# A change to a kernel

A Trainium2 kernel in raw Bass. Each change is traced through the code before it is run; then its result is given, and at the end why.

## The inputs

From the reference program:

~~~python
D_MODEL = 1024
BATCH = 1
SEQ = 1024
DEPTH = 1
GRID_W = 64
CTX_LEN = 256
A_HEAD_DIM = 64
A_HEADS = D_MODEL // A_HEAD_DIM
A_WIDTH = A_HEADS * A_HEAD_DIM
A_DECAY_LORA = 64
A_ICLR_LORA = 64
A_CONV = 3
R_QK_DIM = 256
R_HEADS = D_MODEL // R_QK_DIM
R_V_DIM = 2 * R_QK_DIM
R_QK_WIDTH = R_HEADS * R_QK_DIM
R_V_WIDTH = R_HEADS * R_V_DIM
R_CHUNK = 128
ROPE_BASE = 10000.0
NORM_EPS = 1e-6
A_GN_EPS = 64e-5
R_GN_EPS = 1e-5
L2_EPS = 1e-12
IN_SIZES = (3 * A_WIDTH, A_WIDTH, 2 * A_DECAY_LORA, 2 * A_ICLR_LORA,
            R_QK_WIDTH, R_QK_WIDTH, R_V_WIDTH, R_V_WIDTH, D_MODEL, D_MODEL)
N_IN = sum(IN_SIZES)
_first_inputs = first_inputs
_narrow_inputs = first_inputs
MIX_WIDTH = D_MODEL
ATTN_HEADS = 4
QK_HEAD_DIM = 64
V_HEAD_DIM = 2 * QK_HEAD_DIM
ATTN_WIDTH = ATTN_HEADS * V_HEAD_DIM
QK_WIDTH = ATTN_HEADS * 2 * QK_HEAD_DIM
ROT_DIM = QK_HEAD_DIM // 4
ROPE_THETA = 500000.0
QBLOCK = 128
RNN_WIDTH = MIX_WIDTH - ATTN_WIDTH
RNN_HEADS = 8
RNN_CONV_WIDTH = 4
def setup_inputs(seed=0):
    out = dict(first_inputs(seed))
    for name, value in second_inputs(seed + 1).items():
        if name != "x":
            out[name + "_2"] = value
    return out
def setup_inputs(seed=0):
    import zlib
    import numpy as np
    out = dict(_drawn_inputs(seed))
    spreads = {}
    factors = {}
    for name, (base, spread) in spreads.items():
        noise = np.random.default_rng([zlib.crc32(name.encode()), seed]).standard_normal(out[name].shape)
        drawn = base * np.exp(spread * noise) if base else spread * noise
        out[name] = jnp.asarray(drawn.astype(out[name].dtype))
    for name, factor in factors.items():
        out[name] = (out[name] * factor).astype(out[name].dtype)
    return out
~~~

## The kernel

This version passes the check below. Parts that the changes do not touch are left out, as marked.

~~~python
from contextlib import ExitStack
import numpy as np
import concourse.bass as bass
from concourse import mybir
F32 = mybir.dt.float32
F32R = mybir.dt.float32r
I32 = mybir.dt.int32
ALU = mybir.AluOpType
ACT = mybir.ActivationFunctionType
AX = mybir.AxisListType
P = 128
D = 1024
T = 1024
TC = 256
TA = T + TC
# ... lines 16 to 37 left out
    def done(self, ins):
        self.n += 1
        ins.then_inc(self.sem, 1)
        return ins
    def wait(self, back=0):
        self.eng.wait_ge(self.sem, self.it * self.per + (self.base + self.n - back))
def rep(ap, n):
    return ap.unsqueeze(1).to_broadcast([ap.shape[0], n, ap.shape[1]])
# ... lines 46 to 51 left out
class Ring:
# ... lines 53 to 80 left out
    def split_hi(self, act, l):
# ... lines 82 to 84 left out
        self.nc.scalar.activation(self.hl[:, n % NBUF, 0], raw, ACT.Copy).then_inc(self.hi_done, 1)
    def split_lo(self, dve, l):
# ... lines 87 to 89 left out
        self.nc.vector.tensor_tensor(lo, self.buf[:, (self.base + l) % NBUF], hi.bitcast(F32), ALU.subtract).then_inc(self.cut, 1)
    def split_first(self, eng, scalar):
# ... lines 92 to 94 left out
        if scalar:
            self.landed(eng, 0, 0, 0)
            self.nc.scalar.activation(hi, raw, ACT.Copy).then_inc(self.hi_done, 1)
        else:
            eng.wait_ge(self.hi_done, n + 1)
            self.nc.vector.tensor_tensor(lo, raw, hi.bitcast(F32), ALU.subtract).then_inc(self.cut, 1)
    def part_hi(self, act, k):
# ... lines 102 to 105 left out
        done = self.hi_part if k != self.order[-1] else self.hi_done
        self.nc.scalar.activation(self.hl[:, n % NBUF, 0, part], self.buf[:, base % NBUF, part], ACT.Copy).then_inc(done, 1)
    def part_lo(self, dve, k):
# ... lines 109 to 114 left out
        else:
            dve.wait_ge(self.hi_done, n + 1)
            self.nc.vector.tensor_tensor(lo, self.buf[:, base % NBUF, part], hi.bitcast(F32), ALU.subtract).then_inc(self.cut, 1)
# ... lines 118 to 129 left out
    mm = nc.tensor.matmul(dst, a[0], b[0], start=start, stop=False)
# ... lines 131 to 136 left out
class Modulate:
# ... lines 138 to 148 left out
    def lo(self, dve, k, base):
        dve.wait_ge(self.cut.hi_ready, base + k + 1)
        self.nc.vector.tensor_tensor(self.hl[1][:, k], self.u[k], self.hl[0][:, k].bitcast(F32), ALU.subtract).then_inc(self.cut.lo_ready, 1)
def norm_inputs(nc, G, ring, xT, ada_w, w_first, u, uhl):
    MS, MT, CA, SP, SQ = 16, 24, 2 * HALF, TA // 2, TA // 4
    with ExitStack() as ctx:
        sb = lambda n, s: ctx.enter_context(nc.sbuf_tensor(n, s, F32))
# ... lines 156 to 164 left out
        ps = ctx.enter_context(nc.psum_tensor("ps_norm", [P, 8, HALF], F32))
# ... lines 166 to 173 left out
        with nc.Block() as block:
            @block.sync
            def _(sp):
# ... lines 177 to 192 left out
            def _(pool):
                nc.gpsimd.memset(ones[:], 1.0).then_inc(ones_set, 1)
            @block.scalar
            def _(act):
# ... lines 197 to 211 left out
                nc.scalar.activation(lines[0], ps[:, 4], ACT.Copy).then_inc(line_out, 1)
# ... lines 213 to 216 left out
                nc.scalar.activation(lines[1], ps[:, 5, 0:CH], ACT.Copy).then_inc(line_out, 1)
            @block.tensor
            def _(pe):
# ... lines 220 to 247 left out
            def _(dve):
# ... lines 249 to 283 left out
UNITS = [(i, part) for i in range(KT) for part in range(3)]
# ... lines 285 to 293 left out
def load_pair0(nc, sp, G, X):
    t, into = pair0(G), G["pre"]["b_in"]
    for x in range(2):
        sp.dma_start(t["K"][x], X["K"][0, x]).then_inc(into, 16)
        sp.dma_start(t["AC"][x], X["AR"][0, x, :, 8:10, 0]).then_inc(into, 16)
        sp.dma_start(t["B"][x], X["B"][0, x]).then_inc(into, 16)
    sp.dma_start(t["V"], X["V"][0]).then_inc(into, 16)
def project(nc, G, ring, u, uhl, w_in, w_rv, w_lora, proj, v_tok, X):
# ... lines 302 to 313 left out
    def kind(j):
# ... lines 315 to 338 left out
    with ExitStack() as ctx:
        sb = lambda n, s: ctx.enter_context(nc.sbuf_tensor("pr_" + n, s, F32))
        sem = lambda n: ctx.enter_context(nc.semaphore("pr_" + n))
        par, epsv, cst = G["par"], G["eps"], G["cst"]
        K = lambda n: cst[:, CST[n] * P:(CST[n] + 1) * P]
        PC = lambda n, i: par[:, COL[n] + i:COL[n] + i + 1]
        ps = ctx.enter_context(nc.psum_tensor("pr_ps", [P, 8, HALF], F32))
# ... lines 346 to 349 left out
        AR = [area((5 + 2 * x) * HALF, 4, 2, P) for x in range(2)]
# ... lines 351 to 361 left out
        def names(part):
            x = part < 2
            pe = ["w0", "w1", "a0", "a1", "kk"] + (["bon"] if x else [])
            act = ["tk", "tv"] + (["tr"] if x else []) + ["w0", "w1", "lw0", "lw1", "sq", "a0", "a1", "kkln", "kkr", "dm0", "eA0"] + \
                (["eR0"] if x else []) + ["eB0", "dm1", "eA1"] + (["eR1"] if x else []) + ["eB1", "f0", "f1"] + (["bonA"] if x else [])
            dve = ["ck1", "ck", "cv1", "cv"] + (["cr1", "cr"] if x else [])
            for d in range(2):
                dve += [f"{e}{d}" for e in ("L", "mid", "c", "cm")]
            dve += ["kk"] + (["sum"] if x else []) + ["A0"] + (["R0"] if x else []) + ["kd0", "K0", "b0", "B0", "A1"] + \
                (["R1"] if x else []) + ["kd1", "K1", "b1", "B1"] + (["bon1", "bon", "bonv"] if x else [])
            return {"pe": pe, "act": act, "dve": dve}
# ... lines 373 to 376 left out
        last = lambda n: "bonv" if UNITS[n][1] < 2 else "B1"
        x_units = lambda n: sum(UNITS[a][1] < 2 for a in range(n))
        with nc.Block() as block:
            @block.sync
            def _(sp):
# ... lines 382 to 409 left out
                def store_v(n):
# ... lines 411 to 413 left out
                    sp.dma_start(X["V"][i, :, t0:t0 + w], v_[:, 0:w]).then_inc(out_v, 16)
                def store_x(n, x):
# ... lines 416 to 418 left out
                    if part < 2:
                        sp.dma_start(X["AR"][i, x, :, t0 // P:(t0 + w) // P], AR[x][:]).then_inc(out_x[x], 16)
                    else:
                        sp.dma_start(X["AR"][i, x, :, t0 // P:(t0 + w) // P, 0], AR[x][:, 0:2, 0]).then_inc(out_x[x], 16)
                    sp.dma_start(X["B"][i, x, :, t0:t0 + w], cB[x][:, 0:w]).then_inc(out_x[x], 16)
                    sp.dma_start(X["K"][i, x, :, t0:t0 + w], mK[x][:, 0:w]).then_inc(out_x[x], 16)
                def store_bon(n):
# ... lines 426 to 428 left out
                    sp.dma_start(X["bonv"][i, :, t0:t0 + w], bon[:]).then_inc(out_bon, 16)
# ... lines 430 to 459 left out
            def _(pool):
# ... lines 461 to 464 left out
            def _(pe):
                mmul = nc.tensor.matmul
# ... lines 467 to 495 left out
                def heads(bank, src, w):
                    return mmul(ps[:, bank, 0:w], K("heads64"), src[:, 0:w], start=True, stop=True)
# ... lines 498 to 532 left out
            def _(act):
                A = nc.scalar.activation
                def take(j):
# ... lines 536 to 546 left out
                    if kinds[j] == "copy":
                        A(dst, src, ACT.Copy).then_inc(taken[0], 1)
# ... lines 549 to 621 left out
            def _(dve):
# ... lines 623 to 733 left out
                V.tensor_copy(by(chunk[:]), rep(K("chunk"), 4)).then_inc(der_ready, 1)
# ... lines 735 to 747 left out
class Marks:
    def __init__(self, nc, ctx, name, names):
        self.sem = ctx.enter_context(nc.semaphore(name)) if ctx is not None else nc.alloc_semaphore(name)
        self.names = names
        self.at = {n: k + 1 for k, n in enumerate(names)}
        assert len(self.at) == len(names)
        self.n = 0
        self.i = 0
    def start(self, i=0):
        assert self.n % len(self.names) == 0
        self.i = i
    def done(self, ins, name):
        assert self.names[self.n % len(self.names)] == name, (self.names[self.n % len(self.names)], name)
        self.n += 1
        ins.then_inc(self.sem, 1)
    def wait(self, eng, i, name):
        eng.wait_ge(self.sem, i * len(self.names) + self.at[name])
CST = {n: k for k, n in enumerate(
# ... lines 766 to 783 left out
LEVELS = 7
def rwkv(nc, G, proj, Xd, oa, v_tok, rope):
    with nc.cleanup_on_exit(), ExitStack() as ctx:
        sb = lambda n, s, d=F32: ctx.enter_context(nc.sbuf_tensor("b_" + n, s, d))
        sem = lambda n: nc.alloc_semaphore("b_" + n)
        cst, par = G["cst"], G["par"]
        K = lambda n: cst[:, CST[n] * P:(CST[n] + 1) * P]
        PC = lambda n, i: par[:, COL[n] + i:COL[n] + i + 1]
        AR = [[sb(f"AR{x}{b}", [P, 2, 2, P]) for x in range(2)] for b in range(2)]
        even = pair0(G)
        AC = [even["AC"], [sb(f"AC{x}", [P, 2, P])[:] for x in range(2)]]
        Bt = [even["B"], [sb(f"Bt{x}", [P, TA])[:] for x in range(2)]]
        Kt = [even["K"], [sb(f"Kt{x}", [P, TA])[:] for x in range(2)]]
        Vv = [even["V"], sb("V", [P, TA])[:]]
# ... lines 798 to 801 left out
        tri = two_sets("tri", [P, 4, P])
        MB = two_sets("MB", [P, 4, P + 64])
        MrkT = two_sets("MrkT", [P, 4, P])
# ... lines 805 to 814 stand in the diff
        MakT = [sb(f"MakT{x}", [P, 4, P]) for x in range(2)]
        C0 = [sb(f"C0{x}", [P, 4, P]) for x in range(2)]
        WN = [sb(f"WN{x}", [P, 4, 2, 64]) for x in range(2)]
# ... lines 818 to 820 left out
        S = [sb(f"S{x}", [P, 2, 64]) for x in range(2)]
        ps = ctx.enter_context(nc.psum_tensor("b_ps", [P, 8, HALF], F32))
        bank = lambda x, b: ps[:, 4 * x + b]
# ... lines 824 to 848 stand in the diff
        pool_t = Marks(nc, None, "b_pool_tail", ["osq", "o3", "o4"])
        data_in, fin_in, stored = [G["pre"]["b_in"], sem("data_in1")], sem("fin_in"), sem("stored")
        q_in = [sem(f"q_in{b}") for b in range(2)]
# ... lines 852 to 854 left out
        before = lambda i, n: (i, n - 1) if n else (i - 1, 4)
        after = lambda i, n: ((i, n + 1) if n < 4 else (i + 1, 0)) if (i, n) != UNITS_B[-1] else None
        par_of = lambda i, n: (5 * i + n) % 2
# ... lines 858 to 861 left out
        with nc.Block() as block:
            @block.sync
            def _(sp):
                def load(i):
# ... lines 866 to 869 left out
                    if i:
                        for x in range(2):
                            sp.dma_start(AC[b][x], Xd["AR"][i, x, :, 8:10, 0]).then_inc(data_in[b], 16)
                            sp.dma_start(Bt[b][x], Xd["B"][i, x]).then_inc(data_in[b], 16)
                            sp.dma_start(Kt[b][x], Xd["K"][i, x]).then_inc(data_in[b], 16)
# ... lines 875 to 916 left out
            def _(pool):
                tt, ts = nc.gpsimd.tensor_tensor, nc.gpsimd.tensor_scalar
                def front(i, n):
# ... lines 920 to 927 stand in the diff
                def square(i):
                    t = o[i % 2]
                    dve_t.wait(pool, i, "omu")
                    pool_t.done(tt(osq[:], t[:], t[:], ALU.mult), "osq")
                def finish(i):
# ... lines 933 to 935 left out
                    pool_t.done(tt(t[:], t[:], bonv[:], ALU.add), "o3")
# ... lines 937 to 948 left out
            def _(act):
# ... lines 950 to 955 left out
                def keys_out(i, n, x):
                    e = par_of(i, n)
                    F[x]["pe"].wait(act, i, f"{n}.T1")
                    for c in range(2):
                        F[x]["act"].done(A(KV[x][e][:, c].rearrange("p (h t) c -> p h t c", h=2), by_head(bank(x, 1)[:, 256 * c:256 * c + 256]), ACT.Copy), f"{n}.{'KV'[c]}tok")
                def pairs_out(i, n, x):
                    e = par_of(i, n)
                    F[x]["pe"].wait(act, i, f"{n}.T0")
                    F[x]["act"].done(A(AM[x][e][:, :, 0].rearrange("p (h t) c -> p h t c", h=2), by_head(bank(x, 0)[:, 0:256]), ACT.Copy), f"{n}.Atok")
# ... lines 965 to 980 stand in the diff
                def out(i, n, x):
                    B[x]["pe"].wait(act, i, f"{n}.O1")
                    if i >= 2:
                        act.wait_ge(stored, 16 * (i - 1))
                    B[x]["act"].done(A(o[i % 2][:, at(x, n) * P:(at(x, n) + 2) * P], bank(x, 3)[:, 0:256], ACT.Copy), f"{n}.O")
                for x in range(2):
                    keys_out(0, 0, x)
# ... lines 988 to 999 stand in the diff
                    for x in range(2):
                        y_out(i, n, x, last)
                    for x in range(2):
                        if nxt:
                            pairs_out(*nxt, x)
                        solved(i, n, x)
                    if n == 1 and i:
                        tail(i - 1)
# ... lines 1008 to 1013 stand in the diff
                dve_t.wait(act, HP - 1, "omu")
                pool_t.done(A(osq[:], o[(HP - 1) % 2][:], ACT.Square), "osq")
                A(warm[:], G["eps"][:, 0:1], ACT.Ln)
                tail(HP - 1)
            @block.tensor
            def _(pe):
                mmul = nc.tensor.matmul
# ... lines 1021 to 1032 left out
                def turn_kv(i, n, x):
                    cols = lambda t: slice((at(x, n) + t) * P, (at(x, n) + t + 1) * P)
                    i_, n_ = before(i, n)
                    if n == 0:
                        pe.wait_ge(data_in[i % 2], 16 * 7 * (i // 2 + 1))
# ... lines 1038 to 1044 stand in the diff
                        mm = tp(bank(x, 1)[:, (2 + t) * P:(3 + t) * P], Vv[i % 2][:, cols(t)], K("ident"))
                    F[x]["pe"].done(mm, f"{n}.T1")
                def turn_ab(i, n, x):
                    cols = lambda t: slice((at(x, n) + t) * P, (at(x, n) + t + 1) * P)
                    i_, n_ = before(i, n)
                    if i_ >= 0:
                        L[x]["dve"].wait(pe, i_, f"{n_}.G{last}")
# ... lines 1052 to 1065 left out
                def gram_b(i, n, x):
                    F[x]["act"].wait(pe, i, f"{n}.Btok")
                    F[x]["pe"].done(gram(i, n, x, Bt), f"{n}.gB")
                def gram_k(i, n, x):
                    F[x]["dve"].wait(pe, i, f"{n}.MrbT" if n else f"{n}.tri")
                    F[x]["pe"].done(gram(i, n, x, Kt), f"{n}.gK")
# ... lines 1072 to 1080 stand in the diff
                    F[x]["pe"].done(mm, f"{n}.MakV")
                def quad(bk, lhsT, rhs):
# ... lines 1083 to 1118 stand in the diff
                            for x in range(2):
                                B[x]["dve"].wait(pe, i, "0.QT")
                            variance(i - 1)
                def solve(i, n, x):
                    i_, n_ = before(i, n)
                    L[x]["act"].wait(pe, i, f"{n}.Y{last}")
                    F[x]["pool"].wait(pe, i, f"{n}.AMr")
                    if i_ >= 0:
                        if n_ == 0:
                            B[x]["dve"].wait(pe, i_, "0.QT")
                        else:
                            B[x]["act" if n_ <= 2 else "dve"].wait(pe, i_, f"{n_}.O")
                    if n < 2 and i:
                        dve_t.wait(pe, i - 1, "omu" if n == 0 else "ovar")
                    B[x]["pe"].done(quad(bank(x, 3), Y[x], Rr[x]), f"{n}.C0")
                def product(i, n, x):
                    B[x]["act"].wait(pe, i, f"{n}.C0")
# ... lines 1136 to 1142 stand in the diff
                    B[x]["dve"].wait(pe, i, f"{n}.nY")
                    for t in range(2):
                        for h in range(2):
                            q = 2 * h + t
                            mm = mmul(bank(x, 3)[64 * h:64 * h + 64, t * 192 + f0:(t + 1) * 192], Wt[x][:, q], MB[x][e][:, q, f0:192], start=True, stop=True)
# ... lines 1148 to 1153 left out
                def state_local(i, n, x, k):
                    e, t = par_of(i, n), tile(n, x, k)
                    if k == 0:
                        if n:
                            B[x]["dve"].wait(pe, i, f"{n - 1}.S1")
                    else:
                        B[x]["dve"].wait(pe, i, f"{n}.S0")
# ... lines 1161 to 1179 left out
                def out_carried(i, n, x, k):
                    s = (2 * n + k) % 2
                    if not passes(n, k):
                        B[x]["dve"].wait(pe, i, f"{n}.S0")
# ... lines 1184 to 1190 left out
                                step(i, n, x, k)
                pe.wait_ge(set_up, 8)
                for step in (turn_kv, turn_ab, gram_b, gram_k, start):
# ... lines 1194 to 1200 stand in the diff
                    if nxt:
                        turn_kv(*nxt, 0)
                        turn_kv(*nxt, 1)
                    for x in range(2):
                        y_next(i, n, x, last)
                        if nxt:
                            turn_ab(*nxt, x)
                    solve(i, n, 0)
                    solve(i, n, 1)
                    if nxt:
                        gram_b(*nxt, 0)
                        gram_b(*nxt, 1)
                    product(i, n, 0)
                    product(i, n, 1)
                    if nxt:
                        gram_k(*nxt, 0)
                        gram_k(*nxt, 1)
                    refine(i, n, 0)
                    refine(i, n, 1)
# ... lines 1220 to 1227 stand in the diff
                        states(i, n, k)
                mean(HP - 1)
                variance(HP - 1)
            @block.vector
            def _(dve):
                V = nc.vector
                dm = G["dm"]
                V.tensor_copy(ident_r[:], K("ident")).then_inc(set_up, 1)
                for x in range(2):
                    V.tensor_copy(tri[x][0][:], rep(K("ident"), 4)).then_inc(set_up, 1)
                    V.tensor_copy(tri[x][1][:], rep(K("ident"), 4)).then_inc(set_up, 1)
# ... lines 1239 to 1264 left out
                def masks_b(i, n, x):
                    e = par_of(i, n)
                    F[x]["pe"].wait(dve, i, f"{n}.gB")
                    F[x]["dve"].done(V.copy_predicated(tri[x][e][:], rep(strict[x].bitcast(I32), 4), two(x, 0)), f"{n}.tri")
                    if n:
                        F[x]["dve"].done(V.tensor_tensor(MB[x][e][:, :, 0:P], two(x, 1), rep(incl[x], 4), ALU.mult), f"{n}.MrbT")
                def masks_k(i, n, x):
                    e = par_of(i, n)
                    F[x]["pe"].wait(dve, i, f"{n}.gK")
                    F[x]["dve"].done(V.tensor_tensor(MakT[x][:], two(x, 0), rep(strict[x], 4), ALU.mult), f"{n}.MakT")
# ... lines 1275 to 1285 stand in the diff
                    B[x]["dve"].done(V.scalar_tensor_tensor(nY[x], heads(x, 3)[:, :, 64:P], -1.0, C0[x][:, :, 64:P], ALU.mult, ALU.subtract), f"{n}.nY")
                def passed(i, n, x):
                    B[x]["pe"].wait(dve, i, f"{n}.GQ")
                    two_ = bank(x, 3)[:, 0:384].rearrange("p (t f) -> p t f", t=2)
                    if n:
                        B[x]["dve"].done(V.tensor_tensor(GT[x][:], AR[slot(i, n)][x][:, :, 1], two_[:, :, 0:P], ALU.subtract), f"{n}.GT")
                    B[x]["dve"].done(V.tensor_tensor(QT[x][:], K("ident64").rearrange("p (t f) -> p t f", t=2), two_[:, :, P:192], ALU.subtract), f"{n}.QT")
# ... lines 1293 to 1323 left out
                        else:
                            dve.wait_ge(rot_step, 2 * (piece - 4) + y + 1)
                            V.tensor_tensor(t, t, sw, ALU.add)
# ... lines 1327 to 1342 stand in the diff
                            turn(4 * (n - 2) + m - 2)
                    if nxt:
                        for x in range(2):
                            masks_b(*nxt, x)
                    for x in range(2):
                        residual(i, n, x)
                    if nxt:
                        for x in range(2):
                            masks_k(*nxt, x)
# ... lines 1352 to 1359 stand in the diff
                        for x in range(2):
                            state(i, n, x, k)
                    if n > 2:
# ... lines 1363 to 1398 left out
def retention(nc, G, ring, proj, v_tok, rope, oa, orr, w_next):
    NH = R_HEADS
    BWD = [9, 8, 7, 6, 5, 4, 3, 2, 1]
    with nc.cleanup_on_exit(), ExitStack() as ctx:
        sb = lambda n, s: ctx.enter_context(nc.sbuf_tensor("c_" + n, s, F32))
        sem = lambda n: nc.alloc_semaphore("c_" + n)
        cst, par, epsv = G["cst"], G["par"], G["eps"]
        K = lambda n: cst[:, CST[n] * P:(CST[n] + 1) * P]
# ... lines 1407 to 1423 left out
        ps = ctx.enter_context(nc.psum_tensor("c_ps", [P, 8, HALF], F32))
# ... lines 1425 to 1442 left out
        with nc.Block() as block:
            @block.sync
            def _(sp):
# ... lines 1446 to 1482 left out
            def _(pool):
# ... lines 1484 to 1497 left out
            def _(act):
# ... lines 1499 to 1501 left out
                for x, n in enumerate(("rest", "row")):
                    A(kd[:, x], lg[:, x], ACT.Exp, scale=K(n)[:, 0:1]).then_inc(col_ready, 1)
                    A(cd[:, x], lg[:, x], ACT.Exp, scale=float(P)).then_inc(col_ready, 1)
                def keys(i, g):
# ... lines 1506 to 1511 left out
                    A(two(KF), ps[:, 7], ACT.Copy, scale=kd[:, 0, i:i + 1]).then_inc(kd_done, 1)
                def late(i, t):
                    act.wait_ge(ob_done, ob_at(i, t))
                    A(ob[:, t], ps[:, 4 + t % 2], ACT.Copy).then_inc(ob_out, 1)
# ... lines 1516 to 1534 left out
                for x, n in ((1, "down"), (0, "up")):
                    for i in range(NH):
                        A(qd[:, x, i], K(n), ACT.Exp, scale=lg[:, x, i:i + 1]).then_inc(qd_ready, 1)
                keys(0, 3)
                for x, n in enumerate(("ahead", "behind")):
                    for i in range(NH):
                        A(decay[:, 4 * x + i], K(n), ACT.Exp, scale=lg[:, x, i:i + 1]).then_inc(ex_ready, 1)
# ... lines 1542 to 1561 left out
            def _(pe):
                mmul = nc.tensor.matmul
# ... lines 1564 to 1671 left out
            def _(dve):
# ... lines 1673 to 1678 left out
                def masks():
                    dve.wait_ge(ex_ready, 2 * NH)
                    for x, n in enumerate(("from", "upto")):
                        part = decay[:, 4 * x:4 * x + 4]
                        V.scalar_tensor_tensor(part, part, 1.0 / 16, rep(K(n), NH), ALU.mult, ALU.mult).then_inc(dt_step, 1)
# ... lines 1684 to 1700 left out
                def weigh(Q, x, done, i, free):
# ... lines 1702 to 1707 left out
                    V.tensor_tensor(tiles(Q[:]), tiles(q[i % 2][:]), rep(qd[:, x, i], 16), ALU.mult).then_inc(done, 1)
# ... lines 1709 to 1795 left out
class Cut:
# ... lines 1797 to 1799 left out
    def hi(self, hl, k, src):
        self.nc.scalar.activation(hl[0][:, k], src, ACT.Copy).then_inc(self.hi_ready, 1)
    def lo(self, dve, hl, k, src, n=None):
        dve.wait_ge(self.hi_ready, self.base + (k if n is None else n) + 1)
        self.nc.vector.tensor_tensor(hl[1][:, k], src, hl[0][:, k].bitcast(F32), ALU.subtract).then_inc(self.lo_ready, 1)
    def wait(self, eng, tiles):
        eng.wait_ge(self.lo_ready, self.base + tiles)
# ... lines 1807 to 1824 left out
def mix(nc, G, ring, oa, orr, w_a, w_r, w_o, gates, xT, w2, w_v2, a1, qk, v, xg, x2, rope, table, mask, mask_dram):
# ... lines 1826 to 1828 left out
    with ExitStack() as ctx:
        sem = lambda n: ctx.enter_context(nc.semaphore(f"mx_{n}"))
        sb = lambda n, s, d=F32: ctx.enter_context(nc.sbuf_tensor(f"mx_{n}", s, d))
# ... lines 1832 to 1857 left out
        ps = ctx.enter_context(nc.psum_tensor("mx_ps", [P, 8, HALF], F32))
# ... lines 1859 to 1866 left out
        with nc.Block() as block:
            @block.sync
            def _(sp):
# ... lines 1870 to 1884 left out
            def _(pool):
# ... lines 1886 to 1916 left out
            def _(act):
# ... lines 1918 to 1941 left out
                for m in range(KT):
# ... lines 1943 to 1945 left out
                    A(hp(0, m), other[:, m], ACT.Copy, scale=fw[:, m:m + 1]).then_inc(cut.hi_ready, 1)
# ... lines 1947 to 1952 left out
                A(sums, ps[:, 7], ACT.Copy).then_inc(root, 1)
# ... lines 1954 to 1993 left out
            def _(pe):
# ... lines 1995 to 2082 left out
            def _(dve):
# ... lines 2084 to 2086 left out
                def lo_y(k):
                    dve.wait_ge(cut.hi_ready, cut.base + HK * RP + k + 1)
                    V.scalar_tensor_tensor(hp(1, k), other[:, k], fw[:, k:k + 1], hp(0, k).bitcast(F32), ALU.mult, ALU.subtract).then_inc(cut.lo_ready, 1)
# ... lines 2090 to 2189 left out
def attend(nc, G, ring, qk, v, mask, w_a, w_x, xr, gr, cat, w_next):
    LAM0 = 0.8 - 0.6
    with nc.cleanup_on_exit(), ExitStack() as ctx:
        sem = lambda m: nc.alloc_semaphore(f"at_{m}")
        sb = lambda n, s, d=F32: ctx.enter_context(nc.sbuf_tensor("at_" + n, s, d))
# ... lines 2195 to 2205 left out
        ra, ix, aa, a2, tt = (sb(n, [P, T]) for n in ("ra", "ix", "aa", "a2", "tt"))
        y = sb("y", [P, 2, T])
        hb, l0, l1 = sb("hb", [P, 4, RT]), sb("l0", [P, 2, RT]), sb("l1", [P, RT])
        ps = ctx.enter_context(nc.psum_tensor("at_ps", [P, 8, HALF], F32))
        par = G["par"]
        K = lambda n: G["cst"][:, CST[n] * P:(CST[n] + 1) * P]
# ... lines 2212 to 2221 left out
        S = ps[:, 0:4].rearrange("p (c b) f -> p c (b f)", c=2)
# ... lines 2223 to 2225 left out
        with nc.Block() as block:
            @block.sync
            def _(sp):
# ... lines 2229 to 2237 left out
            def _(pool):
# ... lines 2239 to 2244 left out
            def _(pe):
                pe.wait_ge(lstep, 1)
                nc.tensor.matmul(ps[:, 7, 0:2], K("heads64"), lp[:], start=True, stop=True).then_inc(lam_s, 1)
# ... lines 2248 to 2320 left out
            def _(act):
# ... lines 2322 to 2336 left out
                def turn_out(n):
# ... lines 2338 to 2341 left out
                    A(aT[:, n % 2].rearrange("p a b -> p (a b)")[:, 0:w], TR[:, 0:w], ACT.Copy).then_inc(aT_ready, 1)
                def take(n):
# ... lines 2344 to 2347 left out
                    A(raw[:, h % 2, t], ps[:, 6 + n % 2, 0:P], ACT.Copy).then_inc(taken, 1)
# ... lines 2349 to 2358 left out
                def end(h):
# ... lines 2360 to 2363 left out
                    A(out[:, h % 2, HALF:T], flat_at(h, 1), ACT.Copy, scale=sub_w[:]).then_inc(head_out, 1)
# ... lines 2365 to 2385 left out
                def bend(k):
                    if k:
                        act.wait_ge(u_ready, 2 * k)
                    A(tt[:], ra[:], ACT.Tanh, scale=l1[:, k:k + 1], bias=l1[:, k:k + 1]).then_inc(tn, 1)
                def rise(k):
                    act.wait_ge(m_ready, k + 1)
                    A(tt[:], tt[:], ACT.Sqrt, scale=0.25).then_inc(rt, 1)
# ... lines 2393 to 2425 left out
            def _(dve):
# ... lines 2427 to 2430 left out
                V.tensor_copy(id_r[:], K("ident")).then_inc(rounded, 1)
# ... lines 2432 to 2452 left out
                def peak(n, c):
# ... lines 2454 to 2457 left out
                    V.tensor_reduce(nb[:, n % 2, c:c + 1], S[:, c, 0:w], AX.X, ALU.min).then_inc(nb_ready, 1)
# ... lines 2459 to 2499 left out
                def spare(k):
                    dve.wait_ge(tn, k + 1)
                    dve.wait_ge(ex2, k + 1)
                    V.scalar_tensor_tensor(tt[:], a2[:], 1.0, tt[:], ALU.add, ALU.mult).then_inc(m_ready, 1)
                def enter(k):
                    dve.wait_ge(rt, k + 1)
                    dve.wait_ge(u_ready, 2 * k + 1)
                    V.tensor_tensor(ix[:], ix[:], tt[:], ALU.mult).then_inc(u_ready, 1)
# ... lines 2508 to 2548 left out
def out_up(nc, G, ring, cat, w_o, x2, w_up, w_down, xb, ff, out):
# ... lines 2550 to 2553 left out
    with ExitStack() as ctx:
        sem = lambda n: ctx.enter_context(nc.semaphore(f"ou_{n}"))
        sb = lambda n, s, d=F32: ctx.enter_context(nc.sbuf_tensor(f"ou_{n}", s, d))
# ... lines 2557 to 2567 left out
        up_made, up_taken, padded, step, convolved, gelu, done = (
            sem(m) for m in ("up_made", "up_taken", "padded", "step", "convolved", "gelu", "done"))
        stored = [sem("stored0"), sem("stored1")]
        d_in, d_made, d_taken, d_stored = [sem("d_in0"), sem("d_in1")], sem("d_made"), sem("d_taken"), sem("d_stored")
        ps = ctx.enter_context(nc.psum_tensor("ou_ps", [P, 8, HALF], F32))
# ... lines 2573 to 2582 left out
        with nc.Block() as block:
            @block.sync
            def _(sp):
# ... lines 2586 to 2610 left out
            def _(pool):
# ... lines 2612 to 2630 left out
            def _(act):
# ... lines 2632 to 2636 left out
                for m in range(KT):
                    if m % 4 == 0:
                        ring.split_hi(act, m // 4 + 1)
                    if m % 2 == 0:
                        k = m // 2
                        src = source(act, HK + k)
                        A(a1[:, 0, k], src, ACT.Copy, scale=par[:, rw + k:rw + k + 1]).then_inc(cut.hi_ready, 1)
# ... lines 2644 to 2647 left out
                A(r_sums, ps[:, 7], ACT.Copy).then_inc(r_root, 1)
# ... lines 2649 to 2653 left out
                for m in range(KT):
# ... lines 2655 to 2657 left out
                    A(hp(0, m), xb[:, m], ACT.Copy, scale=par[:, n2 + m:n2 + m + 1]).then_inc(cut.hi_ready, 1)
# ... lines 2659 to 2663 left out
                A(sums, ps[:, 7], ACT.Copy).then_inc(root, 1)
# ... lines 2665 to 2692 left out
            def _(pe):
# ... lines 2694 to 2801 left out
            def _(dve):
                V = nc.vector
                def lo_r(k):
                    dve.wait_ge(cut.hi_ready, cut.base + HK + k + 1)
                    V.scalar_tensor_tensor(a1[:, 1, k], source(None, HK + k), par[:, rw + k:rw + k + 1], a1[:, 0, k].bitcast(F32),
                                           ALU.mult, ALU.subtract).then_inc(cut.lo_ready, 1)
                def lo_x(k):
                    dve.wait_ge(cut.hi_ready, cut.base + HK * RP + k + 1)
                    V.scalar_tensor_tensor(hp(1, k), xb[:, k], par[:, n2 + k:n2 + k + 1], hp(0, k).bitcast(F32), ALU.mult, ALU.subtract).then_inc(cut.lo_ready, 1)
# ... lines 2811 to 2895 left out
def build(nc, din, out):
    with ExitStack() as ctx:
        sb = lambda n, s: ctx.enter_context(nc.sbuf_tensor(n, s, F32))
        G = {"par": sb("par", [P, N_PAR]), "ones": sb("ones", [P, P]), "mod": sb("mod", [P, 24, 2]),
             "eps": sb("eps", [P, 8]), "cst": sb("cst", [P, len(CST) * P]), "par_dram": din["par"], "cst_dram": din["cst"]}
        dram = lambda n, s: nc.dram_tensor(n, s, F32, kind=SCRATCH).ap()
# ... lines 2902 to 2905 left out
        X = {"AR": dram("ar", [KT, 2, P, TA // P, 2, P]), "B": dram("bt", [KT, 2, P, TA]), "K": dram("kt", [KT, 2, P, TA]),
# ... lines 2907 to 3010 left out
~~~

## The check

Each version is built for the chip and then run in the instruction-level simulator with its race detector on. The run must end, and the outputs must be finite and agree with the reference within bounds. A version can fail by a data race, a semaphore race, a deadlock, NaN or inf, wrong values, a read of memory that it has not written, or a refusal by the build. The simulator fills memory that was never written with NaN and refuses most reads of bytes that still belong to an earlier tile.

## Change 1, to the kernel above

~~~diff
--- before.py
+++ after.py
@@ -805,10 +805,9 @@
         AM = two_sets("AM", [P, 4, 2, 64])
         KV = two_sets("KV", [P, 2, 4, 64])
         Mr = [sb(f"Mr{x}", [P, 4, P], F32R) for x in range(2)]
-        X = [sb(f"X{x}", [P, 4, P], F32R) for x in range(2)]
-        Y0 = [sb(f"Y0{x}", [P, 4, P], F32R) for x in range(2)]
-        Y = [sb(f"Y{x}", [P, 4, P], F32R) for x in range(2)]
-        Gs = [sb(f"G{x}", [P, 4, P], F32R) for x in range(2)]
+        EY = [sb(f"EY{x}", [P, 4, 2, P], F32R) for x in range(2)]
+        E, Y = [t[:, :, 0] for t in EY], [t[:, :, 1] for t in EY]
+        Gs = [[sb(f"G{x}{b}", [P, 4, P], F32R) for b in range(2)] for x in range(2)]
         Rr = [sb(f"Rr{x}", [P, 4, P], F32R) for x in range(2)]
         ident_r = sb("ident_r", [P, P], F32R)
         warm = sb("warm", [P, 1])
@@ -824,25 +823,27 @@
         heads = lambda x, b: ps[:, 4 * x + b].rearrange("p (q f) -> p q f", q=4)
         by_head = lambda t: t.rearrange("p (t h c) -> p h t c", t=2, h=2)
         spare = lambda h: bank(h, 3)
-        lev = range(1, LEVELS)
+        both = lambda x: ps[:, 4 * x + 1:4 * x + 3].rearrange("p b (q a f) -> p (b q) a f", q=2, a=2)
         last = LEVELS - 1
-        def front_names(n):
+        def front_names(n, x):
             xs = n > 0
-            return {"pe": ["T1", "T0", "gB", "gK", "XT", "MakV"], "act": ["Ktok", "Vtok", "Atok", "Btok", "X0", "AMv"],
-                    "dve": ["tri", "MrbT", "MakT", "MrkT"] if xs else ["tri", "MakT"], "pool": ["Y0", "Mr", "AMr"]}
-        def level_names(n):
-            xy = sum(([f"X{m}", f"Y{m}"] if m < last else [f"Y{m}"] for m in lev), [])
-            return {"pe": sum(([f"G{m}", f"X{m}", f"Y{m}"] if m < last else [f"G{m}", f"Y{m}"] for m in lev), []),
-                    "act": xy, "dve": [f"G{m}" for m in lev]}
-        def back_names(n):
+            return {"pe": ["T1", "T0", "gB", "gK", "XT", "MakV"], "act": ["Ktok", "Vtok", "Atok", "Btok", "AMv"],
+                    "dve": ["tri", "MrbT", "MakT", "MrkT"] if xs else ["tri", "MakT"], "pool": ["Mr", "Y0", "AMr"]}
+        on_dve = lambda x, m: x == 1 and m in (1, 3)
+        def level_names(n, x):
+            return {"pe": ["F0", "E0"] + sum(([f"F{m}", f"EY{m}"] for m in range(1, 5)), []) + ["F5", "Y5", "Y6"],
+                    "act": ["E0"] + sum(([f"E{m}"] + ([] if on_dve(x, m) else [f"Y{m}"]) for m in range(1, 5)), []) + ["Y5", "Y6"],
+                    "dve": ["G0", "G1"] + sum(([f"G{m}"] + ([f"Y{m - 1}"] if on_dve(x, m - 1) else []) for m in range(2, LEVELS)), [])}
+        def back_names(n, x):
             xs = n > 0
             return {"pe": ["C0", "MC", "XR", "GQ", "Z0"] + (["O0"] if xs else []) + (["Z1"] if n < 4 else []) + (["O1"] if xs else []),
                     "act": ["C0"] + (["O"] if n in (1, 2) else []),
                     "dve": ["R", "W", "nY"] + (["GT"] if xs else []) + ["QT", "S0"] + (["S1"] if n < 4 else []) + (["O"] if n > 2 else [])}
         def marks(kind, names):
-            return [{e: Marks(nc, None, f"b_{e}_{kind}{x}", sum(([f"{n}.{q}" for q in names(n)[e]] for n in range(5)), []))
-                     for e in names(0)} for x in range(2)]
+            return [{e: Marks(nc, None, f"b_{e}_{kind}{x}", sum(([f"{n}.{q}" for q in names(n, x)[e]] for n in range(5)), []))
+                     for e in ("pe", "act", "dve", "pool") if e in names(0, x)} for x in range(2)]
         F, L, B = marks("front", front_names), marks("level", level_names), marks("back", back_names)
+        y_mark = lambda x, m: L[x]["dve" if on_dve(x, m) else "act"]
         pe_t = Marks(nc, None, "b_pe_tail", ["mu", "var"])
         act_t = Marks(nc, None, "b_act_tail", ["oln", "or"])
         dve_t = Marks(nc, None, "b_dve_tail", ["omu0", "omu", "ovar0", "ovar", "on", "oaff"])
@@ -920,8 +921,12 @@
                     e = par_of(i, n)
                     for x in range(2):
                         F[x]["dve"].wait(pool, i, f"{n}.tri")
-                        F[x]["pool"].done(tt(Y0[x][:], tri[x][e][:], rep(K("lev0"), 4), ALU.mult), f"{n}.Y0")
                         F[x]["pool"].done(ts(Mr[x][:], tri[x][e][:], 1.0, None, ALU.mult), f"{n}.Mr")
+                    for x in range(2):
+                        i_, n_ = before(i, n)
+                        if i_ >= 0:
+                            B[x]["pe"].wait(pool, i_, f"{n_}.XR")
+                        F[x]["pool"].done(tt(Y[x], tri[x][e][:], rep(K("lev0"), 4), ALU.mult), f"{n}.Y0")
                     for x in range(2):
                         F[x]["act"].wait(pool, i, f"{n}.AMv")
                         F[x]["pool"].done(ts(Rr[x][:], AM[x][e][:].rearrange("p q a c -> p q (a c)"), 1.0, None, ALU.mult), f"{n}.AMr")
@@ -965,16 +970,19 @@
                     F[x]["act"].done(A(MB[x][e][:, :, P:P + 64].rearrange("p (h t) c -> p h t c", h=2), by_head(bank(x, 0)[:, 256:512]), ACT.Copy), f"{n}.Btok")
                 def start_out(i, n, x):
                     e = par_of(i, n)
-                    F[x]["pe"].wait(act, i, f"{n}.XT")
-                    F[x]["act"].done(A(X[x][:], heads(x, 1), ACT.Copy), f"{n}.X0")
                     F[x]["pe"].wait(act, i, f"{n}.MakV")
                     F[x]["act"].done(A(AM[x][e][:, :, 1], bank(x, 0)[:, 0:256].rearrange("p (q c) -> p q c", q=4), ACT.Copy), f"{n}.AMv")
-                def x_out(i, n, x, m):
-                    L[x]["pe"].wait(act, i, f"{n}.X{m}")
-                    L[x]["act"].done(A(X[x][:], heads(x, 1), ACT.Copy), f"{n}.X{m}")
+                def e_first(i, n, x):
+                    L[x]["pe"].wait(act, i, f"{n}.E0")
+                    L[x]["act"].done(A(E[x], heads(x, 1), ACT.Copy), f"{n}.E0")
+                def ey_out(i, n, x, m):
+                    L[x]["pe"].wait(act, i, f"{n}.EY{m}")
+                    L[x]["act"].done(A(E[x], both(x)[:, :, 0], ACT.Copy), f"{n}.E{m}")
+                    if not on_dve(x, m):
+                        L[x]["act"].done(A(Y[x], both(x)[:, :, 1], ACT.Copy), f"{n}.Y{m}")
                 def y_out(i, n, x, m):
                     L[x]["pe"].wait(act, i, f"{n}.Y{m}")
-                    L[x]["act"].done(A(Y[x][:], heads(x, 2), ACT.Copy), f"{n}.Y{m}")
+                    L[x]["act"].done(A(Y[x], heads(x, 2), ACT.Copy), f"{n}.Y{m}")
                 def solved(i, n, x):
                     B[x]["pe"].wait(act, i, f"{n}.C0")
                     B[x]["act"].done(A(C0[x][:], heads(x, 3), ACT.Copy), f"{n}.C0")
@@ -988,12 +996,15 @@
                     pairs_out(0, 0, x)
                 for x in range(2):
                     start_out(0, 0, x)
+                for x in range(2):
+                    e_first(0, 0, x)
                 for i, n in UNITS_B:
                     nxt = after(i, n)
-                    for m in range(1, last):
+                    for m in range(1, 5):
                         for x in range(2):
-                            x_out(i, n, x, m)
-                            y_out(i, n, x, m)
+                            ey_out(i, n, x, m)
+                    for x in range(2):
+                        y_out(i, n, x, 5)
                     if nxt:
                         for x in range(2):
                             keys_out(*nxt, x)
@@ -1008,6 +1019,8 @@
                     if nxt:
                         for x in range(2):
                             start_out(*nxt, x)
+                        for x in range(2):
+                            e_first(*nxt, x)
                     if n in (1, 2):
                         for x in range(2):
                             out(i, n, x)
@@ -1038,7 +1051,8 @@
                     if n:
                         pe.wait_ge(q_in[slot(i, n)], q_count(i, n))
                     if i_ >= 0:
-                        L[x]["act"].wait(pe, i_, f"{n_}.X{last - 1}")
+                        L[x]["act"].wait(pe, i_, f"{n_}.E4")
+                        y_mark(x, 4).wait(pe, i_, f"{n_}.Y4")
                     for t in range(2):
                         tp(bank(x, 1)[:, t * P:(t + 1) * P], Kt[i % 2][x][:, cols(t)], K("ident"))
                     for t in range(2):
@@ -1072,9 +1086,9 @@
                 def start(i, n, x):
                     e = par_of(i, n)
                     F[x]["dve"].wait(pe, i, f"{n}.MrkT" if n else f"{n}.MakT")
-                    F[x]["pool"].wait(pe, i, f"{n}.Y0")
+                    F[x]["pool"].wait(pe, i, f"{n}.Mr")
                     for q in range(4):
-                        mm = mmul(bank(x, 1)[:, q * P:(q + 1) * P], Y0[x][:, q], ident_r[:], start=True, stop=True)
+                        mm = mmul(bank(x, 1)[:, q * P:(q + 1) * P], Mr[x][:, q], ident_r[:], start=True, stop=True)
                     F[x]["pe"].done(mm, f"{n}.XT")
                     for q in range(4):
                         mm = mmul(bank(x, 0)[:, q * 64:(q + 1) * 64], MakT[x][:, q], KV[x][e][:, 1, q], start=True, stop=True)
@@ -1083,36 +1097,42 @@
                     for q in range(4):
                         mm = mmul(bk[:, q * P:(q + 1) * P], lhsT[:, q], rhs[:, q], start=True, stop=True)
                     return mm
-                def g(i, n, x, m):
+                def f(i, n, x, m):
+                    if m == 0:
+                        F[x]["act"].wait(pe, i, f"{n}.AMv")
+                    else:
+                        L[x]["act"].wait(pe, i, f"{n}.E{m - 1}")
+                    L[x]["dve"].wait(pe, i, f"{n}.G{m}")
+                    L[x]["pe"].done(quad(bank(x, 0), E[x] if m else Mr[x], Gs[x][m % 2]), f"{n}.F{m}")
+                def e_first(i, n, x):
+                    L[x]["dve"].wait(pe, i, f"{n}.G0")
+                    L[x]["pe"].done(quad(bank(x, 1), Gs[x][0], Mr[x]), f"{n}.E0")
+                def ey(i, n, x, m):
+                    i_, n_ = before(i, n)
                     if m == 1:
-                        F[x]["act"].wait(pe, i, f"{n}.AMv")
-                        F[x]["pool"].wait(pe, i, f"{n}.Mr")
+                        F[x]["pool"].wait(pe, i, f"{n}.Y0")
+                        if i_ >= 0:
+                            B[x]["dve"].wait(pe, i_, f"{n_}.S1" if n_ < 4 else f"{n_}.S0")
                     else:
-                        L[x]["act"].wait(pe, i, f"{n}.X{m - 1}")
-                    L[x]["pe"].done(quad(bank(x, 0), Mr[x], X[x]), f"{n}.G{m}")
-                def x_next(i, n, x, m):
+                        y_mark(x, m - 1).wait(pe, i, f"{n}.Y{m - 1}")
+                    for q in range(4):
+                        mm = mmul(both(x)[:, q], Gs[x][m % 2][:, q], EY[x][:, q], start=True, stop=True)
+                    L[x]["pe"].done(mm, f"{n}.EY{m}")
+                def y_next(i, n, x, m):
                     L[x]["dve"].wait(pe, i, f"{n}.G{m}")
-                    if m > 1:
-                        L[x]["act"].wait(pe, i, f"{n}.Y{m - 1}")
-                    L[x]["pe"].done(quad(bank(x, 1), Y0[x] if m == 1 else Y[x], Gs[x]), f"{n}.X{m}")
-                def y_next(i, n, x, m):
-                    i_, n_ = before(i, n)
-                    if m == 1 and i_ >= 0:
-                        B[x]["dve"].wait(pe, i_, f"{n_}.S1" if n_ < 4 else f"{n_}.S0")
-                    if m == last:
-                        L[x]["dve"].wait(pe, i, f"{n}.G{m}")
-                        L[x]["act"].wait(pe, i, f"{n}.Y{m - 1}")
-                    L[x]["pe"].done(quad(bank(x, 2), Gs[x], Y0[x] if m == 1 else Y[x]), f"{n}.Y{m}")
+                    if m == 5:
+                        y_mark(x, 4).wait(pe, i, f"{n}.Y4")
+                    else:
+                        L[x]["act"].wait(pe, i, f"{n}.Y5")
+                    L[x]["pe"].done(quad(bank(x, 2), Gs[x][m % 2], Y[x]), f"{n}.Y{m}")
                 def levels(i, n):
-                    for m in lev:
-                        if m > 1:
-                            g(i, n, 0, m)
-                            y_next(i, n, 1, m - 1)
-                            g(i, n, 1, m)
-                        if m < last:
-                            x_next(i, n, 0, m)
-                            y_next(i, n, 0, m)
-                            x_next(i, n, 1, m)
+                    for m in range(1, 6):
+                        for x in range(2):
+                            f(i, n, x, m)
+                            if m < 5:
+                                ey(i, n, x, m)
+                            else:
+                                y_next(i, n, x, m)
                         if m == 1 and i and n == 0:
                             mean(i - 1)
                         if m == 1 and i and n == 1:
@@ -1136,7 +1156,7 @@
                     B[x]["pe"].done(quad(bank(x, 3), tri[x][par_of(i, n)], C0[x]), f"{n}.MC")
                 def refine(i, n, x):
                     B[x]["dve"].wait(pe, i, f"{n}.R")
-                    B[x]["pe"].done(quad(bank(x, 3), Y[x], Gs[x]), f"{n}.XR")
+                    B[x]["pe"].done(quad(bank(x, 3), Y[x], Gs[x][1]), f"{n}.XR")
                 def passing(i, n, x):
                     e = par_of(i, n)
                     f0 = 0 if n else P
@@ -1194,7 +1214,8 @@
                     for x in range(2):
                         step(0, 0, x)
                 for x in range(2):
-                    g(0, 0, x, 1)
+                    f(0, 0, x, 0)
+                    e_first(0, 0, x)
                 for i, n in UNITS_B:
                     nxt = after(i, n)
                     levels(i, n)
@@ -1220,8 +1241,9 @@
                     if nxt:
                         start(*nxt, 0)
                         start(*nxt, 1)
-                        g(*nxt, 0, 1)
-                        g(*nxt, 1, 1)
+                        for x in range(2):
+                            f(*nxt, x, 0)
+                            e_first(*nxt, x)
                     passing(i, n, 0)
                     passing(i, n, 1)
                     for k in range(2):
@@ -1275,11 +1297,17 @@
                     if n:
                         F[x]["dve"].done(V.tensor_tensor(MrkT[x][e][:], two(x, 1), rep(incl[x], 4), ALU.mult), f"{n}.MrkT")
                 def join(i, n, x, m):
-                    L[x]["pe"].wait(dve, i, f"{n}.G{m}")
-                    L[x]["dve"].done(V.tensor_tensor(Gs[x][:], heads(x, 0), rep(K(f"lev{m}"), 4), ALU.mult), f"{n}.G{m}")
+                    if m == 0:
+                        F[x]["pe"].wait(dve, i, f"{n}.XT")
+                    else:
+                        L[x]["pe"].wait(dve, i, f"{n}.F{m - 1}")
+                    L[x]["dve"].done(V.tensor_tensor(Gs[x][m % 2][:], heads(x, 0 if m else 1), rep(K(f"lev{m}"), 4), ALU.mult), f"{n}.G{m}")
+                def y_out(i, n, x, m):
+                    L[x]["pe"].wait(dve, i, f"{n}.EY{m}")
+                    L[x]["dve"].done(V.tensor_copy(Y[x], both(x)[:, :, 1]), f"{n}.Y{m}")
                 def residual(i, n, x):
                     B[x]["pe"].wait(dve, i, f"{n}.MC")
-                    B[x]["dve"].done(V.tensor_tensor(Gs[x][:], AM[x][par_of(i, n)][:].rearrange("p q a c -> p q (a c)"), heads(x, 3), ALU.subtract), f"{n}.R")
+                    B[x]["dve"].done(V.tensor_tensor(Gs[x][1][:], AM[x][par_of(i, n)][:].rearrange("p q a c -> p q (a c)"), heads(x, 3), ALU.subtract), f"{n}.R")
                 def refined(i, n, x):
                     B[x]["pe"].wait(dve, i, f"{n}.XR")
                     B[x]["dve"].done(V.tensor_tensor(Wt[x], C0[x][:, :, 0:64], heads(x, 3)[:, :, 0:64], ALU.add), f"{n}.W")
@@ -1327,16 +1355,21 @@
                 for step in (masks_b, masks_k):
                     for x in range(2):
                         step(0, 0, x)
-                for x in range(2):
-                    join(0, 0, x, 1)
+                for m in range(2):
+                    for x in range(2):
+                        join(0, 0, x, m)
                 for i, n in UNITS_B:
                     nxt = after(i, n)
                     if n == 0:
                         for x in range(2):
                             zero(i, x)
-                    for m in lev:
-                        for x in range(2 if m > 1 else 0):
-                            join(i, n, x, m)
+                    for m in range(1, LEVELS):
+                        if m > 1:
+                            for x in range(2):
+                                join(i, n, x, m)
+                            for x in range(2):
+                                if on_dve(x, m - 1):
+                                    y_out(i, n, x, m - 1)
                         if i and (n, m) in tail:
                             tail[n, m](i - 1)
                         if i == HP - 1 and n >= 2 and 2 <= m < 6:
@@ -1352,8 +1385,9 @@
                     for x in range(2):
                         refined(i, n, x)
                     if nxt:
-                        for x in range(2):
-                            join(*nxt, x, 1)
+                        for m in range(2):
+                            for x in range(2):
+                                join(*nxt, x, m)
                     for x in range(2):
                         passed(i, n, x)
                     for k in range(1 if n == 4 else 2):
~~~

### Trace

1. The hunks, in order.
   - SBUF: X, Y0, Y and Gs become EY[x] `[P,4,2,P]` (E and Y are its halves) and two Gs per x.
   - Names: front, level and back lists take x. X0 goes, Mr precedes Y0, and E, F and EY marks appear. `both(x)` views banks 4x+1 and 4x+2.
   - Pool: Mr first, then Y0 into Y after the previous XR.
   - ACT: `e_first`, `ey_out`, and `y_out` for levels 5 and 6.
   - PE: `turn_kv` waits E4 and Y4, `start` transposes Mr, and `f`, `e_first`, `ey` and `y_next` form the levels. `refine` reads Gs[x][1].
   - DVE: `join` covers m=0..6, `y_out` handles x=1 at m=1,3, and the residual goes into Gs[x][1].

2. Space and views. The old set is four tiles of 4·128·4 = 2048 B, 8 KiB per x. The new set is EY at 4096 B plus two Gs at 2048 B, again 8 KiB. `both(x)` has shape [P,4,2,128]: b steps 512, q steps 256 with count 2, so (b q) merges to one step of 256. Item q covers 256 fp32 in one bank: q=0,1 in 4x+1, q=2,3 in 4x+2. The rhs `EY[x][:, q]` is [P,2,128], matching. Each `start=True` clears written-bits of the bank, but no level product accumulates over two matmuls, so nothing of theirs is lost.

3. Algebra. Write M = tri, X for the old transpose of Y.
   - Old: G1 = (MᵀX0)∘lev1, X1 = Y0ᵀG1, Y1 = G1ᵀY0.
   - New: G0 = Mᵀ∘lev0, F0 = MᵀG0, G1 = F0∘lev1, E0 = G0ᵀM. If G0 = Y0ᵀ then E0 = Y0M and F1 = E0ᵀG1 = MᵀX1, the old pre-mask G2.
   - Middle: E2 = G2ᵀE1 = Y2M and F3 = E2... corrected: `f` at m=3 reads E2 and G3, so F3 = E2ᵀG3 = MᵀX3, giving G4.
   - End: F5 = E4ᵀG5 gives G6, and Y6 = G6ᵀY5. E5 is not needed, and none is made.

4. Is G0 = Y0ᵀ? It needs lev0 symmetric on the blocks used. The constants are left out. `rep(K("lev0"), 4)` served both x with separate `strict[x]` masks; if those are the two directions, as the names suggest, the one lev0 already covers both triangles. This is likely, not shown.

5. Mark orders.
   - PE per x: F0,E0 before the levels; then F1,EY1..F4,EY4,F5,Y5 from `range(1, 6)`; then Y6 from `y_next(i, n, x, last)`. This equals the list.
   - ACT x=0: E0,E1,Y1,..E4,Y4,Y5,Y6. For x=1, Y1 and Y3 are absent.
   - DVE x=1: G0,G1,G2,Y1,G3,G4,Y3,G5,G6, as the loop emits (join m, then Y m-1).
   - Pool: Mr,Y0,AMr. Front ACT: AMv follows Btok. All agree.

6. Overwrites of Gs. G2 writes Gs[0], read by F0 and E0; `join` waits F1, later on PE, and the Trainium skill's TensorE page says matmuls complete in program order. G4 writes Gs[0], read by F2 and EY2; F3 follows them. Residual writes Gs[1], read by F5 and Y5, and waits MC, later still. The next unit's G0 writes Gs[0] (last reader Y6) after XT, and G1 writes Gs[1] (last reader XR) after `refined` waited XR. Ordered throughout.

7. Overwrites of E, Y and Mr. E_m waits EY_m, which follows F_m, so E_{m-1} is read out. Y_m on either engine waits EY_m; EY_m itself waited Y_{m-1} through `y_mark`, so ACT and DVE writes are ordered. Pool's Y0 for the next unit waits the previous XR, last reader of Y after C0. Pool's Mr waits the next tri; DVE emits that after join(2) waited F1, whose count includes F0 and E0. Could the first EY read Y before Pool wrote it? `ey` at m=1 has `F[x]["pool"].wait(pe, i, f"{n}.Y0")`, so no.

8. PE writes against PSUM reads.
   - Bank 0: F0 waits AMv (ACT's read of MakV); F_m waits G_m (DVE's read of F_{m-1}); `turn_ab` waits G6.
   - Bank 1: XT is read by G0, and E0 waits G0. EY1 follows `f` at m=1, which waited E0's copy.
   - Bank 2: EY1 waits the previous S1 or S0; Y5 waits Y4, and `f` at m=5 waited E4; Y6 waits Y5.
   - `turn_kv` waits E4 and Y4 before bank 1 is reused, while Y5 lives in bank 2 only.

9. Is there a cycle? At a unit's turn PE issues refine, then `start` (needs Mr and MakT or MrkT), F0 x0 (AMv, G0), E0, the same for x1, then passing. DVE issues refined, G0 x0 and x1 (XT), then G1 (F0). ACT issues start_out for both, then e_first for both, then out. AMv needs MakV only; E0 needs G0 only; passing needs nY, made by `refined` before the joins. Pool emits both Mr before waiting XR, so `start` is not held. In the levels, G2 x1 needs F1 x1, issued with EY1 before F2; Y1 on DVE needs EY1 x1, already issued; EY2 needs Y1. No cycle appears in printed lines; the Pool loop and tail table are left out.

10. ACT and DVE on one bank. For x=1, m=1, ACT runs `A(E[x], both(x)[:, :, 0], ACT.Copy)` and DVE runs `V.tensor_copy(Y[x], both(x)[:, :, 1])`. Both read banks 5 and 6, and both wait only `EY1`. No mark separates them; m=3 repeats it. The bytes are disjoint and both are reads, so there is no memory hazard by value. The Trainium skill's PSUM page, however, says two engines reading one bank and quadrant at once raise a collision on silicon, disjoint columns included. Overlap is possible: ACT first copies x=0's E1 and Y1, DVE first does both G2 joins. Whether the simulator's detector counts two reads as a conflict is not stated. This stays open, the one real risk.

11. Operand legality. Pool writes Y from tri and a constant in SBUF, with no PSUM operand. DVE and ACT read PSUM and write F32R in SBUF, as the old X copies did. Every matmul that the change touches pairs F32R with F32R: Mr with ident_r, E or Mr with Gs, Gs with EY. Rounding now enters through E, but `refine` still corrects against tri and AM.

12. Weighing. Values, marks, buffer reuse and waits close. The lev0 symmetry is likely rather than shown. The riskiest access is Y0 written into the shared EY tile, closed by `B[x]["pe"].wait(pool, i_, f"{n_}.XR")`. The unordered reads of banks 5 and 6 would be a bank conflict if the detector includes read against read; an ordinary race needs a write, and none is involved. The forecast is a pass, with B as the next most likely.

Verdict before the run: it passes the check (chance of passing: 73 in 100).

### Result

The version failed with a data race.

~~~text
PsumBankConflict: PSUM bank conflict (core 0): Activation READ(b_ps) and the earlier DVE READ(b_ps) both use PSUM bank 5, partitions 0-31, and nothing orders them: the earlier instruction is DVE instruction #973 and engine Activation is only synchronized with DVE instructions through #968.
Prior Instruction I-27789 : DVE TensorCopy wait:S[b_pe_level1]>=4 out=[dt.float32r@b_EY1_set+128:[[1024, 128], [256, 4], [1, 128]]] in=[dt.float32@b_ps_set+2688:[[4096, 128], [256, 4], [1, 128]]]  update:S[b_dve_level1]++1
Current Instruction I-13101 : ACT Activation wait:S[b_pe_level1]>=4 out=[dt.float32r@b_EY1_set:[[1024, 128], [256, 4], [1, 128]]] in=[dt.float32@b_ps_set+2560:[[4096, 128], [256, 4], [1, 128]], 0, 1, 0] func=ActivationFunctionType.Copy  update:S[b_act_level1]++1
~~~

## Trying a fix

Step 10 found it: DVE #973, `y_out` for x=1, and the Activation copy of E both wait only `b_pe_level1` >= 4 (F0, E0, F1, EY1) and read bank 5. DVE must await ACT's E mark; inside `y_out` that covers m=1, m=3 and bank 6.

~~~diff
--- before.py
+++ after.py
@@ -1305,4 +1305,5 @@
                 def y_out(i, n, x, m):
                     L[x]["pe"].wait(dve, i, f"{n}.EY{m}")
+                    L[x]["act"].wait(dve, i, f"{n}.E{m}")
                     L[x]["dve"].done(V.tensor_copy(Y[x], both(x)[:, :, 1]), f"{n}.Y{m}")
                 def residual(i, n, x):
~~~

ACT's E read now ends before DVE's Y read starts, and ACT's next read of banks 5 and 6 follows a PE product that awaited that Y. E1 and E3 exist in the ACT list, and no count changes. The E copy needs only EY, already issued, so no printed cycle arises; the next join but one rested on that E anyway. Left-out tail code or a further hidden bank conflict is the remaining risk. Chance of passing: 82 in 100.

The patched version passed the check.

The pass confirms that an order between the two copies clears the message; the patched version was not run on a chip. The patch cures the fault and gives up only the overlap of those copies for x=1 at levels 1 and 3.

"DVE must await ACT's E mark" is too strong: ACT waiting for DVE's Y would also order them.

## Why change 1 failed

Two engines may not read one PSUM bank and quadrant without an order, even in disjoint columns. The message applies this rule, and the Trainium skill's PSUM page agrees: such reads raise `PSUM_COLLISION`, and colliding readers mostly get wrong data. A chip would be harmed whenever the two copies overlap in time, which nothing prevents (not run).

Before the change ACT made both copies, X from bank 4x+1 and Y from bank 4x+2, so these copies never put two engines on one bank. The change put E and Y columns into both banks and gave Y1 and Y3 of x=1 to DVE.

The trace in hindsight. Step 10 found the exact pair and the missing mark, and cited the page. It then left the matter open because "Whether the simulator's detector counts two reads as a conflict is not stated". Its sentence "there is no memory hazard by value" is false for PSUM, because colliding readers can get wrong data though nobody writes.

Step 12 went wrong by resolving that doubt towards a pass with "an ordinary race needs a write, and none is involved". That assumed the memory-race definition governs PSUM banks. The PSUM page names reads against reads as well. That, with the printed `both(x)` view and the two identical `EY{m}` waits, made a failure the likelier forecast. Step 12 also says that "waits close" and names Y0's write into the EY tile as the riskiest access. That write is ordered by its wait on XR, while the pair of step 10 was ordered by nothing.

Step 8 tested PE writes against reads only, so reader-against-reader pairs had no step of their own until step 10.

Step 9 is loose on order: PE issues `start` for both x first, then F0 and E0 for each x. The no-cycle finding is unaffected.

To carry over. When a change splits one PSUM evacuation between ScalarE and VectorE, check each pair of accesses by bank and quadrant, reads included. Two reads by different engines in one bank and quadrant need an order even in disjoint columns, just as a write and a read do.
